# A change to a kernel

A Trainium2 kernel in raw Bass. Each change is traced through the code before it is run; then its result is given, and at the end why.

## The inputs

From the reference program:

~~~python
D_MODEL = 1024
BATCH = 1
SEQ = 512
DEPTH = 1
HG_HEADS = 4
HG_DIM = 128
HG_WIDTH = HG_HEADS * HG_DIM
CHUNK = 64
ATT_Q_HEADS = 8
ATT_KV_HEADS = 2
ATT_HEAD_DIM = 64
ATT_GROUP = ATT_Q_HEADS // ATT_KV_HEADS
ATT_WIDTH = ATT_Q_HEADS * ATT_HEAD_DIM
KV_WIDTH = ATT_KV_HEADS * ATT_HEAD_DIM
WINDOW = 128
BLOCK = 128
NUM_BUCKETS = 32
MAX_DISTANCE = 128
D_FF = 2816
N_MOD = 9
EPS = 1e-6
MIX_WIDTH = HG_WIDTH + ATT_WIDTH
IN_SPLITS = (HG_WIDTH, HG_WIDTH, HG_WIDTH, HG_WIDTH, HG_WIDTH, ATT_WIDTH, KV_WIDTH, KV_WIDTH)
D_IN = sum(IN_SPLITS)
kernel_name = "hybrid_hgrn2_swa_macaron_encoder"
_drawn_inputs = setup_inputs
def setup_inputs(seed: int = 0) -> dict:
    key = jax.random.key(seed)
    ks = jax.random.split(key, 16)
    L, D, F = DEPTH, D_MODEL, D_FF
    nrm = jax.random.normal
    return {
        "x": nrm(ks[0], (BATCH, SEQ, D), jnp.float32),
        "c": nrm(ks[1], (BATCH, D), jnp.float32),
        "w_ada": nrm(ks[2], (L, D, N_MOD * D), jnp.float32) * 0.02,
        "b_ada": nrm(ks[3], (L, N_MOD * D), jnp.float32) * 0.02,
        "norm_g": 1.0 + 0.02 * nrm(ks[4], (L, 3, D), jnp.float32),
        "w_ffn1_in": nrm(ks[5], (L, D, 2 * F), jnp.float32) * D ** -0.5,
        "w_ffn1_out": nrm(ks[6], (L, F, D), jnp.float32) * F ** -0.5,
        "w_ffn2_in": nrm(ks[7], (L, D, 2 * F), jnp.float32) * D ** -0.5,
        "w_ffn2_out": nrm(ks[8], (L, F, D), jnp.float32) * F ** -0.5,
        "w_mix_in": nrm(ks[9], (L, D, D_IN), jnp.float32) * D ** -0.5,
        "w_mix_out": nrm(ks[10], (L, MIX_WIDTH, D), jnp.float32) * MIX_WIDTH ** -0.5,
        "hgrn_lb": nrm(ks[11], (2, L + 1, HG_WIDTH), jnp.float32),
        "hgrn_norm_g": 1.0 + 0.02 * nrm(ks[12], (L, HG_WIDTH), jnp.float32),
        "qk_norm_g": 1.0 + 0.02 * nrm(ks[13], (L, 2, ATT_HEAD_DIM), jnp.float32),
        "attn_sink": 0.5 * nrm(ks[14], (L, ATT_Q_HEADS), jnp.float32),
        "rel_bias": 0.5 * nrm(ks[15], (NUM_BUCKETS, ATT_Q_HEADS), jnp.float32),
    }
def setup_inputs(seed=0):
    import zlib
    import numpy as np
    out = dict(_drawn_inputs(seed))
    spreads = {}
    factors = {'b_ada': 2.725,
     'norm_g': 7.524,
     'hgrn_lb': 4.606,
     'hgrn_norm_g': 8.0,
     'qk_norm_g': 8.0,
     'attn_sink': 8.0,
     'rel_bias': 4.103}
    for name, (base, spread) in spreads.items():
        noise = np.random.default_rng([zlib.crc32(name.encode()), seed]).standard_normal(out[name].shape)
        drawn = base * np.exp(spread * noise) if base else spread * noise
        out[name] = __import__('jax').numpy.asarray(drawn.astype(out[name].dtype))
    for name, factor in factors.items():
        out[name] = (out[name] * factor).astype(out[name].dtype)
    return out
~~~

## The kernel

This version passes the check below. Parts that the changes do not touch are left out, as marked.

~~~python
import math
from contextlib import ExitStack
import concourse.bass as bass
import numpy as np
from concourse import mybir
P = 128
TOK = 512
D = 1024
DT = D // P
TT = TOK // P
FF = 2816
FT = FF // P
FPAIRS = FT // 2
HH = 4
QH, KVH, DH = 8, 2, 64
# ... lines 16 to 20 left out
NB, MAXD = 32, 128
EPS = 1e-6
NEG = -1e30
ROW = 512
BW = 3 * P
# ... lines 26 to 40 left out
Z_AQ, Z_AK, Z_AV, Z_Q, Z_FF, Z_FB, Z_I, Z_G = 0, 4, 5, 6, 10, 14, 18, 22
# ... lines 42 to 49 left out
        half = NB // 2
# ... lines 51 to 68 left out
def build(nc, x, c, w_ada, b_ada, norm_g, w_ffn1_in, w_ffn1_out, w_ffn2_in, w_ffn2_out,
# ... lines 70 to 77 left out
    shear = nc.dram_tensor("bias_shear", [P * (QH * ROW + 1)], f32).ap()
    base = (nc.sbuf_base + 63) // 64 * 64
    top = [base]
    def at(name, shape, dt, offset):
        return nc.alloc_sbuf_tensor_at(name, shape, dt, offset=offset)
    def take(nbytes):
        here = top[0]
        top[0] += (nbytes + 63) // 64 * 64
        return here
    KB = 1024
    TILE = TOK * 4
    xT = at("xT", [P, DT, TOK], f32, take(DT * TILE))
    o_hi = take(DT * TILE)
    o_lo = take(DT * TILE)
# ... lines 92 to 102 stand in the diff
    tot_b = at("tot_b", [P, 1024], f32, o_ada + 16 * KB)
    ident = at("ident", [P, P], f32, take(512))
    ones = at("ones", [P, P], f32, take(512))
    masks = at("masks", [P, LEVELS, P], mybir.dt.uint8, take(1024))
    vec = at("vec", [P, P], f32, take(512))
    modv = at("modv", [P, 9 * DT], f32, take(288))
    cact = at("cact", [P, DT], f32, take(32))
    fac = at("fac", [P, 3, DT], f32, take(96))
# ... lines 111 to 122 left out
    x_nat = at("x_nat", [P, TT, D], f32, region + 64 * KB)
# ... lines 124 to 126 left out
    sq = at("sq", [P, DT, TOK], f32, region)
    tmod = at("tmod", [P, DT, TOK], f32, region + 16 * KB)
    rt = at("rt", [P, TOK], f32, region + 32 * KB)
    rinv = at("rinv", [P, TOK], f32, region + 34 * KB)
# ... lines 131 to 153 left out
    with ctx:
        bank = [ctx.enter_context(nc.psum_tensor(f"bank{i}", [P, TOK], f32)) for i in range(8)]
        def sem(name):
            return ctx.enter_context(nc.semaphore(name))
# ... lines 158 to 164 left out
        raw_ready = [sem("raw_ready0"), sem("raw_ready1")]
        whi_done, wlo_done, stage_done = sem("whi_done"), sem("wlo_done"), sem("stage_done")
        consts_loaded = sem("consts_loaded")
        rows_loaded = sem("rows_loaded")
# ... lines 169 to 186 stand in the diff
        norms = [Norm(r) for r in range(3)]
        x_upd = [sem(f"x_upd{r}") for r in range(3)]
        fac_done = [sem(f"fac_done{r}") for r in range(3)]
        class Ffn:
            def __init__(self, f, n0, w_in, w_out, r):
                self.n0, self.n1, self.r = n0, n0 + 2 * FPAIRS, r
                self.w_in = w_in.rearrange("(k p) m -> p k m", p=P)
# ... lines 194 to 199 stand in the diff
        qk_sqd, qk_ss, qk_rt, qk_rr, qk_bc, qk_n = (sem(n) for n in (
            "qk_sqd", "qk_ss", "qk_rt", "qk_rr", "qk_bc", "qk_n"))
        sel_done = sem("sel_done")
        av_tr, av_cp = sem("av_tr"), sem("av_cp")
        lg_mm, lg_max, lg_neg, lg_exp, lg_snk, lg_den, lg_inv, lg_p = (sem(n) for n in (
            "lg_mm", "lg_max", "lg_neg", "lg_exp", "lg_snk", "lg_den", "lg_inv", "lg_p"))
        p_tr, p_cp, o_mm, o_hid, o_lod = (sem(n) for n in ("p_tr", "p_cp", "o_mm", "o_hid", "o_lod"))
        hg_q, hg_sig, hg_prep, hg_g = sem("hg_q"), sem("hg_sig"), sem("hg_prep"), sem("hg_g")
        hg_qp = sem("hg_qp")
        v_tr, v_act, v_dve = sem("v_tr"), sem("v_act"), sem("v_dve")
# ... lines 210 to 216 left out
        def as_f32(ap):
            return ap.bitcast(f32)
# ... lines 219 to 224 left out
        def unit(u):
            n, j, g = u // QH, u % QH // 2, u % 2
            return n, j, g, j + GRP * g
        UNITS = TT * QH
        def halves(ap, b):
            return ap.rearrange("p (n two b) -> p n two b", two=2, b=b)
# ... lines 231 to 245 stand in the diff
                    sp.dma_start(raw[u][:].rearrange("p (k m) -> p k m", k=DT),
# ... lines 247 to 269 stand in the diff
                    for jj in range(2):
                        for g in range(KVH):
                            col = jj * P + g * DH
                            sp.dma_start(dst[:, :, col:col + DH], wq[:, :, g, 2 * m + jj, :]
                                         ).then_inc(raw_ready[n % 2], 16)
                else:
                    col = 5 * HW_ + AW if m == 2 else (m - 3) * 2 * P
                    sp.dma_start(dst, wmi[:, :, col:col + 2 * P]).then_inc(raw_ready[n % 2], 16)
            for m in range(M_MIXOUT):
                n = N_MIXOUT + m
                slot_free(n)
                dst = raw[n % 2][:].rearrange("p (k m) -> p k m", k=DT)
                wmo = w_mix_out[0][:, 2 * P * m:2 * P * (m + 1)]
                sp.dma_start(dst[:, 0:HH, :], wmo[0:HW_, :].rearrange("(k p) m -> p k m", p=P)
                             ).then_inc(raw_ready[n % 2], 16)
                for g in range(KVH):
# ... lines 286 to 303 stand in the diff
            pool.wait_ge(pool_set, 3)
            nc.gpsimd.memset(relb[NB:NB + 1, :], 1.0).then_inc(pool_set, 1)
# ... lines 306 to 329 stand in the diff
        def _(a):
            sc = nc.scalar
# ... lines 332 to 338 left out
            for half in range(2):
                a.dma_start(rows[R_QKG:R_QKG + 2, half * DH:(half + 1) * DH], qk_norm_g[0]).then_inc(rows_loaded, 16)
            def whi(n, reg=None):
                m = n if reg is None else reg + n
                a.wait_ge(raw_ready[n % 2], raw_value(n) if reg is None else 8 * reg + raw_value(n))
                if n >= 2:
                    a.wait_ge(stage_done, m - 1)
                sc.activation(w_hi[n % 2][:], raw[n % 2][:], ACT.Copy).then_inc(whi_done, 1)
            a.wait_ge(rows_T, 1)
# ... lines 348 to 364 stand in the diff
            def norm_hi(nm):
                for d in range(DT):
                    a.wait_ge(nm.t, d + 1)
                    sc.activation(h_hi[:, d, :], tmod[:, d, :], ACT.Identity,
                                  bias=modv[:, 3 * nm.r * DT + d:3 * nm.r * DT + d + 1]).then_inc(nm.hi, 1)
            norm_stats(norms[0])
            for h in range(QH):
                a.wait_ge(bias_mm, h + 1)
                sc.activation(rowpad[:, h, :], bank[h][:], ACT.Copy).then_inc(rowpad_done, 1)
            a.wait_ge(sink_mm, 1)
            sc.activation(sink_b[:], bank[5][:, 0:QH], ACT.Copy).then_inc(sink_done, 1)
            a.wait_ge(rowpad_done, QH)
            a.dma_start(shear.rearrange("(p e) -> p e", p=P)[:, 0:QH * ROW],
# ... lines 378 to 395 stand in the diff
                with a.Fori(0, (FPAIRS - 3) // 2) as i:
                    for s in range(2):
                        whi(n1 + 2 + s, 2 * i)
                        ahi(2 * i + 2 + s, s)
                if not last:
                    whi(n1 + FPAIRS - 1)
# ... lines 402 to 448 left out
            for u in range(UNITS + 2):
                if u < UNITS:
# ... lines 451 to 453 left out
                    sc.activation(lg[u % 4][:, 0:w * P], lg[u % 4][:, 0:w * P], ACT.Exp,
                                  bias=st[:, 1, u:u + 1], accum_out=st[:, 2, u:u + 1]).then_inc(lg_exp, 1)
                    sc.activation(st[:, 3, u:u + 1], sink_b[:, h:h + 1], ACT.Exp,
                                  bias=st[:, 1, u:u + 1]).then_inc(lg_snk, 1)
# ... lines 458 to 465 left out
            for h in range(HH):
# ... lines 467 to 470 left out
                sc.activation(at1[s][:].rearrange("p s t -> p (s t)"), bank[h][:], ACT.Copy).then_inc(far_act, 1)
# ... lines 472 to 477 left out
            sc.activation(rth[:], bank[4][0:HH, :], ACT.Sqrt, bias=eps_t[0:HH, :], scale=1.0 / P).then_inc(oh_rt, 1)
            for h in range(HH):
                a.wait_ge(oh_m, h + 1)
                sc.activation(h_hi[:, h, :], z[:, Z_Q + h, :], ACT.Copy).then_inc(mx_hi, 1)
            for m in range(M_MIXOUT - 1):
                whi(N_MIXOUT + m + 2)
            norm_stats(norms[2])
# ... lines 485 to 492 stand in the diff
        def _(v):
            ve = nc.vector
            def wlo(n, reg=None):
# ... lines 496 to 516 stand in the diff
                return lb_t[:, i, :].rearrange("p (d h) -> p d h", d=2)
            ve.tensor_tensor(dh(0), l0[:, 0], l0[:, 1], ALU.max).then_inc(lb_dve, 1)
            v.wait_ge(lb_dve, 1)
# ... lines 520 to 559 stand in the diff
            ve.reciprocal(lb_t[:, 0, :], lb_t[:, 5, :]).then_inc(lb_dve, 1)
            v.wait_ge(lb_dve, 5)
# ... lines 562 to 616 stand in the diff
                ve.tensor_copy(z[:, 2 * m + 1, :], bank[2 * (m % 2) + 1][:]).then_inc(z_dve, 1)
                wlo(n + 2)
                if m in (7, 9):
# ... lines 620 to 623 left out
                    for h in range(HH):
                        one, low = omlb[:, d * HH + h:d * HH + h + 1], lbv[:, d * HH + h:d * HH + h + 1]
                        ve.tensor_scalar(z[:, zf + h, :], z[:, zf + h, :], one, None, ALU.mult).then_inc(hg_prep, 1)
                        ve.tensor_scalar(gate[d][:, h, :], gate[d][:, h, :], one, low, ALU.mult, ALU.add
# ... lines 628 to 630 left out
                    ve.tensor_tensor(qp[d][:], zt(Z_Q, HH), gate[d][:], ALU.mult).then_inc(hg_qp, 1)
# ... lines 632 to 638 stand in the diff
            ve.reciprocal(rrq[:], rtq[:]).then_inc(qk_rr, 1)
            for j in range(5):
                v.wait_ge(qk_bc, j + 1)
                v.wait_ge(qg_done, 1)
                g = qg8[:] if j < 4 else vec[:, R_QKG + 1:R_QKG + 2]
                ve.scalar_tensor_tensor(z[:, Z_AQ + j, :], z[:, Z_AQ + j, :], g, bank[2 + j % 2][:],
                                        ALU.mult, ALU.mult).then_inc(qk_n, 1)
# ... lines 646 to 741 left out
            for m in range(M_MIXOUT):
                if m < M_MIXOUT - 1:
                    wlo(N_MIXOUT + m + 2)
                v.wait_ge(stage_done, N_MIXOUT + m + 1)
                for cc in range(2):
                    d = 2 * m + cc
                    ve.scalar_tensor_tensor(xT[:, d, :], bank[2 * (m % 2) + cc][:], gates[:, 1, d:d + 1],
# ... lines 749 to 755 stand in the diff
            def three(out_ap, wh, wl, xh, xl, first, last):
# ... lines 757 to 765 stand in the diff
                ins.then_inc(stage_done, 1)
            pe.wait_ge(consts_loaded, 80)
            pe.wait_ge(rows_loaded, 16 * 7)
            te.transpose(bank[0][:, 0:P], rows[:], ident[:]).then_inc(rows_T, 1)
            pe.wait_ge(x_loaded, 16)
            pe.wait_ge(vec_done, 1)
            for d in range(DT):
# ... lines 773 to 799 stand in the diff
                          start=True, stop=True).then_inc(bias_mm, 1)
            pe.wait_ge(rowpad_done, 6)
# ... lines 802 to 853 stand in the diff
                te.transpose(bank[0][:, t * P:(t + 1) * P], z[:, Z_AV, t * P:(t + 1) * P], ident[:])
            ins = None
            for t in range(TT):
                for h in range(HH):
                    ins = te.transpose(bank[4 + t][:, h * P:(h + 1) * P], z[:, Z_I + h, t * P:(t + 1) * P], ident[:])
                    if t == 0 and h == 0:
                        ins.then_inc(av_tr, 1)
                    if h == HH - 1:
                        ins.then_inc(v_tr, 1)
            pe.wait_ge(qk_sqd, 1)
            for j in range(5):
                ins = te.matmul(bank[1][0:10, :], ind_qk[:, 8 - 2 * j:18 - 2 * j], qk_sq[:, j, :],
# ... lines 866 to 873 left out
            def p_transpose(u):
# ... lines 875 to 878 left out
                for i in range(w):
                    ins = te.transpose(bank[4 + u % 2][:, i * P:(i + 1) * P], lg[u % 4][:, i * P:(i + 1) * P], ident[:])
# ... lines 881 to 958 left out
            def values(h):
                pe.wait_ge(far_act, 2 * (h + 1))
                pe.wait_ge(far_dve, h + 1)
                for t in range(TT):
                    for s in range(TT):
# ... lines 964 to 969 left out
                        ins = te.matmul(bank[h][:, t * P:(t + 1) * P], z[:, Z_I + s, h * P:(h + 1) * P], part,
# ... lines 971 to 978 left out
            for h in range(HH):
                pe.wait_ge(o_sqd, h + 1)
                ins = te.matmul(bank[4][0:HH, :], ind_h[:, 3 - h:7 - h], o_sq[:, h, :],
# ... lines 982 to 985 left out
            for h in range(HH):
                te.matmul(bank[(5, 6, 7, 1)[h]][:], ident[0:HH, h:h + 1].to_broadcast([HH, P]), rrh[:],
                          start=True, stop=True).then_inc(oh_bc, 1)
            pe.wait_ge(mx_lo, HH)
            for m in range(M_MIXOUT):
                n = N_MIXOUT + m
                pe.wait_ge(wlo_done, n + 1)
# ... lines 993 to 1005 stand in the diff
    import numpy as _np
# ... lines 1007 to 1020 left out
~~~

## The check

Each version is built for the chip and then run in the instruction-level simulator with its race detector on. The run must end, and the outputs must be finite and agree with the reference within bounds. A version can fail by a data race, a semaphore race, a deadlock, NaN or inf, wrong values, a read of memory that it has not written, or a refusal by the build. The simulator fills memory that was never written with NaN and refuses most reads of bytes that still belong to an earlier tile.

## Change 1, to the kernel above

~~~diff
--- before.py
+++ after.py
@@ -92,11 +92,15 @@
     h_hi = at("h_hi", [P, DT, TOK], f32r, o_hi)
     h_lo = at("h_lo", [P, DT, TOK], f32r, o_lo)
     raw = [at(f"w_raw{s}", [P, 2048], f32, take(8 * KB)) for s in range(2)]
-    w_hi = [at(f"w_hi{s}", [P, 2048], f32r, take(8 * KB)) for s in range(2)]
-    w_lo = [at(f"w_lo{s}", [P, 2048], f32r, take(8 * KB)) for s in range(2)]
+    o_w_hi0, o_w_hi1, o_w_lo0, o_w_lo1 = (take(8 * KB) for _ in range(4))
+    w_hi = [at(f"w_hi{s}", [P, 2048], f32r, o) for s, o in enumerate((o_w_hi0, o_w_hi1))]
+    w_lo = [at(f"w_lo{s}", [P, 2048], f32r, o) for s, o in enumerate((o_w_lo0, o_w_lo1))]
     o_ada = take(20 * KB)
     ada = [at(f"ada{s}", [P, 2, D], f32, o_ada + s * 8 * KB) for s in range(2)]
     ada_acc = at("ada_acc", [P, D], f32, o_ada + 16 * KB)
+    first_ada = ada + [at(f"ada_first{i}", [P, 2, D], f32, o) for i, o in enumerate(
+        (o_hi, o_hi + 8 * KB, o_lo, o_lo + 8 * KB, o_w_hi1, o_w_lo1))]
+    ada_acc2 = at("ada_acc2", [P, 2, D], f32, o_lo + 8 * KB)
     bias = at("bias", [P, QH, BW], f32, o_ada)
     sel_qk = at("sel_qk", [10, 5, P], f32, o_ada + 12 * KB)
     tot_f = at("tot_f", [P, 1024], f32, o_ada + 12 * KB)
@@ -169,18 +173,21 @@
         x_loaded = sem("x_loaded")
         pool_set = sem("pool_set")
         ada_ready = [sem("ada_ready0"), sem("ada_ready1")]
+        first_ready = ada_ready + [sem(f"ada_first_ready{i}") for i in range(6)]
         acc_step, ada_mm, ada_out = sem("acc_step"), sem("ada_mm"), sem("ada_out")
         rows_T, vec_done, cact_done = sem("rows_T"), sem("vec_done"), sem("cact_done")
-        x_tr, xT_act, xT_dve = sem("x_tr"), sem("xT_act"), sem("xT_dve")
+        x_tr, xT_act = sem("x_tr"), sem("xT_act")
         bias_mm, rowpad_done = sem("bias_mm"), sem("rowpad_done")
         bias_stored, bias_loaded = sem("bias_stored"), sem("bias_loaded")
         sink_mm, sink_done = sem("sink_mm"), sem("sink_done")
         lb_dve, lb_exp, qg_done = sem("lb_dve"), sem("lb_exp"), sem("qg_done")
         out_stored = sem("out_stored")
         y_tr, y_done = sem("y_tr"), sem("y_done")
+        FFN_ORDER = (4, 5, 6, 7, 0, 1, 2, 3)
         class Norm:
             def __init__(self, r):
-                self.r, self.bank = r, bank[(0, 0, 4)[r]]
+                self.r, self.bank = r, bank[(0, 4, 4)[r]]
+                self.order = FFN_ORDER if r == 1 else tuple(range(DT))
                 self.sq, self.ss, self.rt = sem(f"n{r}_sq"), sem(f"n{r}_ss"), sem(f"n{r}_rt")
                 self.rinv, self.t = sem(f"n{r}_rinv"), sem(f"n{r}_t")
                 self.hi, self.lo = sem(f"n{r}_hi"), sem(f"n{r}_lo")
@@ -194,6 +201,7 @@
                 self.w_out = w_out.rearrange("(j t p) m -> p j t m", p=P, t=2)
                 self.silu, self.act = sem(f"f{f}_silu"), sem(f"f{f}_act")
                 self.ahi, self.alo = sem(f"f{f}_ahi"), sem(f"f{f}_alo")
+                self.out = sem(f"f{f}_out")
         ffns = [Ffn(1, N_FFN1, w_ffn1_in[0], w_ffn1_out[0], 0),
                 Ffn(2, N_FFN2, w_ffn2_in[0], w_ffn2_out[0], 2)]
         z_act, z_dve = sem("z_act"), sem("z_dve")
@@ -231,15 +239,30 @@
         block = ctx.enter_context(nc.Block())
         @block.sync
         def _(sp):
+            wa = w_ada[0].rearrange("(k p) m -> p k m", p=P)
+            def load_first(v, kk):
+                j = 1 - v
+                sp.dma_start(first_ada[4 * v + kk][:], wa[:, 2 * kk:2 * kk + 2, j * D:(j + 1) * D]
+                             ).then_inc(first_ready[4 * v + kk], 16)
+            def load_ada(v, kk):
+                sp.wait_ge(acc_step, 8 * v + 2 * (kk - 1))
+                sp.dma_start(ada[kk % 2][:], wa[:, 2 * kk:2 * kk + 2, bass.ds(v * D, D)]
+                             ).then_inc(ada_ready[kk % 2], 16)
             sp.dma_start(ident[:], ident_c.ap()).then_inc(consts_loaded, 16)
+            load_first(0, 0)
+            load_first(0, 1)
+            sp.dma_start(x_nat[:], x[0].rearrange("(t p) d -> p t d", p=P)).then_inc(x_loaded, 16)
+            load_first(0, 2)
+            load_first(0, 3)
             sp.dma_start(sink_r[:], attn_sink).then_inc(consts_loaded, 16)
             sp.dma_start(table[:], table_c.ap()).then_inc(consts_loaded, 16)
             sp.dma_start(masks[:], masks_c.ap()).then_inc(consts_loaded, 16)
             sp.dma_start(relb[0:NB, :], rel_bias).then_inc(consts_loaded, 16)
-            sp.dma_start(x_nat[:], x[0].rearrange("(t p) d -> p t d", p=P)).then_inc(x_loaded, 16)
+            for kk in range(4):
+                load_first(1, kk)
             def slot_free(n):
                 sp.wait_ge(wlo_done, n - 1)
-            def load_ffn(f):
+            def load_ffn(f, with_ada):
                 def load_in(i, u, free=True):
                     if free:
                         slot_free(f.n0 + 2 * i + u)
@@ -247,23 +270,44 @@
                                  f.w_in[:, :, bass.ds(u * FF + i * (2 * P), 2 * P)]).then_inc(raw_ready[u], 16)
                 load_in(0, 0, f.n0 > 0)
                 load_in(0, 1, f.n0 > 0)
-                with sp.Fori(1, FPAIRS) as i:
-                    load_in(i, 0)
-                    load_in(i, 1)
+                if with_ada:
+                    with sp.Fori(0, (FPAIRS - 1) // 2) as i:
+                        for q in range(2):
+                            for u in range(2):
+                                load_ada(i + 2, 2 * q + u)
+                                load_in(2 * i + (q + 1), u)
+                else:
+                    with sp.Fori(1, FPAIRS) as i:
+                        load_in(i, 0)
+                        load_in(i, 1)
                 def load_out(j, s):
-                    slot_free(f.n1 + j)
+                    slot_free(j + f.n1)
                     sp.dma_start(raw[s][:].rearrange("p (t m) -> p t m", t=2),
                                  f.w_out[:, bass.ds(j, 1), :, :].rearrange("p o t m -> p (o t) m")
                                  ).then_inc(raw_ready[s], 16)
                 load_out(0, 0)
-                with sp.Fori(0, (FPAIRS - 1) // 2) as i:
-                    load_out(2 * i + 1, 1)
-                    load_out(2 * i + 2, 0)
-            load_ffn(ffns[0])
+                load_out(1, 1)
+                if with_ada:
+                    with sp.Fori(0, 2) as i:
+                        for q in range(4):
+                            load_ada(i + 7, q)
+                            load_out(4 * i + (2 + q), q % 2)
+                    load_out(FPAIRS - 1, 0)
+                else:
+                    with sp.Fori(1, FPAIRS // 2) as i:
+                        load_out(2 * i, 0)
+                        load_out(2 * i + 1, 1)
+                    load_out(FPAIRS - 1, 0)
+            load_ffn(ffns[0], True)
             wmi = w_mix_in[0].rearrange("(k p) m -> p k m", p=P)
             wq = wmi[:, :, 5 * HW_:5 * HW_ + AW].rearrange("p k (g j d) -> p k g j d", g=KVH, j=GRP)
             for m in range(M_MIXIN):
                 n = N_MIXIN + m
+                if m == 2:
+                    sp.wait_ge(bias_stored, 16)
+                    sp.wait_ge(ada_mm, 8)
+                    sp.dma_start(bias[:], shear[P - 1:P - 1 + P * QH * ROW]
+                                 .rearrange("(p h j) -> p h j", h=QH, j=ROW)[:, :, 0:BW]).then_inc(bias_loaded, 16)
                 slot_free(n)
                 dst = raw[n % 2][:].rearrange("p (k m) -> p k m", k=DT)
                 if m < 2:
@@ -286,18 +330,14 @@
                     src = wmo[HW_ + g * GRP * DH:HW_ + (g + 1) * GRP * DH, :]
                     sp.dma_start(dst[g * DH:(g + 1) * DH, HH:DT, :],
                                  src.rearrange("(j d) m -> d j m", d=DH)).then_inc(raw_ready[n % 2], 16)
-            load_ffn(ffns[1])
-            for half in range(2):
-                sp.wait_ge(y_done, 4 * (half + 1))
+            load_ffn(ffns[1], False)
+            for q, half in enumerate((1, 0)):
+                sp.wait_ge(y_done, 4 * (q + 1))
                 sp.dma_start(out[0].rearrange("(t p) d -> p t d", p=P)[:, :, half * 512:(half + 1) * 512],
                              y[:, :, half * 512:(half + 1) * 512]).then_inc(out_stored, 16)
             sp.wait_ge(out_stored, 32)
         @block.gpsimd
         def _(pool):
-            wa = w_ada[0].rearrange("(k p) m -> p k m", p=P)
-            def load_ada(j, kk):
-                pool.dma_start(ada[kk % 2][:], wa[:, 2 * kk:2 * kk + 2, bass.ds(j * D, D)]
-                               ).then_inc(ada_ready[kk % 2], 16)
             nc.gpsimd.memset(rows[:], 0.0).then_inc(pool_set, 1)
             nc.gpsimd.memset(ones[:], 1.0).then_inc(pool_set, 1)
             nc.gpsimd.memset(eps_t[:], EPS).then_inc(pool_set, 1)
@@ -306,24 +346,11 @@
             pool.wait_ge(pool_set, 4)
             nc.gpsimd.memset(ind_qk[:], 0.0).then_inc(pool_set, 1)
             nc.gpsimd.memset(ind_h[:], 0.0).then_inc(pool_set, 1)
-            load_ada(0, 0)
-            load_ada(0, 1)
             pool.wait_ge(pool_set, 6)
             nc.gpsimd.memset(ind_qk[0:DH, 8:9], 1.0).then_inc(pool_set, 1)
             nc.gpsimd.memset(ind_qk[DH:P, 9:10], 1.0).then_inc(pool_set, 1)
             pool.wait_ge(pool_set, 8)
             nc.gpsimd.memset(ind_h[:, 3:4], 1.0).then_inc(pool_set, 1)
-            for kk in range(2, 4):
-                pool.wait_ge(acc_step, 2 * (kk - 1))
-                load_ada(0, kk)
-            with pool.Fori(1, 9) as j:
-                for kk in range(4):
-                    pool.wait_ge(acc_step, 8 * j + 2 * (kk - 1))
-                    load_ada(j, kk)
-            pool.wait_ge(bias_stored, 16)
-            pool.wait_ge(ada_mm, 9)
-            pool.dma_start(bias[:], shear[P - 1:P - 1 + P * QH * ROW]
-                           .rearrange("(p h j) -> p h j", h=QH, j=ROW)[:, :, 0:BW]).then_inc(bias_loaded, 16)
             pool.wait_ge(lg_mm, UNITS)
             nc.gpsimd.memset(a_diag[:], 0.0).then_inc(a_zero, 1)
         @block.scalar
@@ -348,17 +375,12 @@
             sc.activation(vec[:], bank[0][:, 0:P], ACT.Copy).then_inc(vec_done, 1)
             a.wait_ge(vec_done, 1)
             sc.activation(cact[:], vec[:, R_C:R_C + DT], ACT.Silu).then_inc(cact_done, 1)
-            whi(0)
-            whi(1)
-            for d in range(0, DT, 2):
+            for d in range(DT):
                 a.wait_ge(x_tr, d + 1)
                 sc.activation(xT[:, d, :], bank[d][:], ACT.Copy).then_inc(xT_act, 1)
             def norm_stats(nm):
-                for d in range(DT):
-                    if nm.r:
-                        a.wait_ge(x_upd[nm.r - 1], d + 1)
-                    else:
-                        a.wait_ge(xT_dve if d % 2 else xT_act, d // 2 + 1)
+                for q, d in enumerate(nm.order):
+                    a.wait_ge(x_upd[nm.r - 1] if nm.r else xT_act, q + 1)
                     sc.activation(sq[:, d, :], xT[:, d, :], ACT.Square).then_inc(nm.sq, 1)
                 a.wait_ge(nm.ss, 1)
                 sc.activation(rt[:], nm.bank[:], ACT.Sqrt, bias=eps_t[:], scale=1.0 / D).then_inc(nm.rt, 1)
@@ -378,18 +400,22 @@
                         rowpad[:].rearrange("p h j -> p (h j)")).then_inc(bias_stored, 16)
             a.wait_ge(lb_dve, 3)
             sc.activation(lb_t[:, 3:5, :], lb_t[:, 1:3, :], ACT.Exp).then_inc(lb_exp, 1)
+            whi(0)
             norm_hi(norms[0])
+            a.wait_ge(acc_step, 16)
+            whi(1)
             a.wait_ge(bias_stored, 16)
             def ffn_act(f, last):
+                a.sem_inc(f.silu, 1)
                 with a.Fori(0, FPAIRS) as i:
                     whi(f.n0 + 2, 2 * i)
-                    a.wait_ge(f.act, i)
+                    a.wait_ge(f.act, i + 1)
                     sc.activation(sil[:, 0, :], bank[0][:], ACT.Silu)
                     sc.activation(sil[:, 1, :], bank[1][:], ACT.Silu).then_inc(f.silu, 1)
                     whi(f.n0 + 3, 2 * i)
                 def ahi(j, s):
                     sc.activation(a_hi[s][:], act[:, bass.ds(2 * j, 2), :], ACT.Copy).then_inc(f.ahi, 1)
-                a.wait_ge(f.act, FPAIRS)
+                a.wait_ge(f.act, FPAIRS + 1)
                 ahi(0, 0)
                 ahi(1, 1)
                 n1 = f.n1
@@ -485,8 +511,8 @@
             norm_hi(norms[2])
             whi(N_FFN2 + 1)
             ffn_act(ffns[1], True)
-            for d in range(DT):
-                a.wait_ge(y_tr, d + 1)
+            for q, d in enumerate(FFN_ORDER):
+                a.wait_ge(y_tr, q + 1)
                 sc.activation(y[:, :, d * P:(d + 1) * P], bank[d][:].rearrange("p (t q) -> p t q", q=P),
                               ACT.Copy).then_inc(y_done, 1)
         @block.vector
@@ -496,21 +522,22 @@
                 v.wait_ge(whi_done, n + 1 if reg is None else reg + (n + 1))
                 ve.tensor_tensor(w_lo[n % 2][:], raw[n % 2][:], as_f32(w_hi[n % 2][:]), ALU.subtract
                                  ).then_inc(wlo_done, 1)
-            def ada_chunk(j, kk):
-                v.wait_ge(ada_ready[kk % 2], 32 * j + (16 * (kk // 2) + 16))
+            def ada_chunk(vec_no, kk, acc, chunk=None):
+                if chunk is None:
+                    chunk = ada[kk % 2]
+                    v.wait_ge(ada_ready[kk % 2], 32 * vec_no + (16 * (kk // 2) - 32))
                 for t in range(2):
                     k = 2 * kk + t
                     if k == 0:
-                        ins = ve.tensor_scalar(ada_acc[:], ada[0][:, 0, :], cact[:, 0:1], None, ALU.mult)
+                        ins = ve.tensor_scalar(acc, chunk[:, 0, :], cact[:, 0:1], None, ALU.mult)
                     else:
-                        v.wait_ge(acc_step, 8 * j + k)
-                        ins = ve.scalar_tensor_tensor(ada_acc[:], ada[kk % 2][:, t, :], cact[:, k:k + 1],
-                                                      ada_acc[:], ALU.mult, ALU.add)
+                        v.wait_ge(acc_step, 8 * vec_no + k)
+                        ins = ve.scalar_tensor_tensor(acc, chunk[:, t, :], cact[:, k:k + 1], acc, ALU.mult, ALU.add)
                     ins.then_inc(acc_step, 1)
-            def ada_finish(j):
-                v.wait_ge(ada_mm, j + 1)
-                ve.tensor_tensor(modv[:, bass.ds(j * DT, DT)], bank[4][:, 0:DT], vec[:, bass.ds(j * DT, DT)],
-                                 ALU.add).then_inc(ada_out, 1)
+            def ada_finish(vec_no, j, n=1):
+                v.wait_ge(ada_mm, vec_no + 1)
+                ve.tensor_tensor(modv[:, bass.ds(j * DT, n * DT)], bank[3 + n][:, 0:n * DT],
+                                 vec[:, bass.ds(j * DT, n * DT)], ALU.add).then_inc(ada_out, 1)
             v.wait_ge(cact_done, 1)
             l0 = vec[:, R_LB:R_LB + 16].rearrange("p (d l h) -> p l d h", d=2, l=2)
             def dh(i):
@@ -520,40 +547,53 @@
             ve.tensor_tensor(dh(1), l0[:, 0], dh(0), ALU.subtract).then_inc(lb_dve, 1)
             ve.tensor_tensor(dh(2), l0[:, 1], dh(0), ALU.subtract).then_inc(lb_dve, 1)
             ve.tensor_scalar(qg8[:], vec[:, R_QKG:R_QKG + 1], DH ** -0.5, None, ALU.mult).then_inc(qg_done, 1)
-            for j in range(2):
-                for kk in range(4):
-                    ada_chunk(j, kk)
-                if j == 0:
-                    for d in range(1, DT, 2):
-                        v.wait_ge(x_tr, d + 1)
-                        ve.tensor_copy(xT[:, d, :], bank[d][:]).then_inc(xT_dve, 1)
-                ada_finish(j)
-            wlo(0)
-            wlo(1)
             def factor(r, vectors):
                 v.wait_ge(ada_out, vectors)
                 ve.scalar_tensor_tensor(fac[:, r, :], modv[:, (3 * r + 1) * DT:(3 * r + 2) * DT], 1.0,
                                         vec[:, R_NORMG + r * DT:R_NORMG + (r + 1) * DT], ALU.add, ALU.mult
                                         ).then_inc(fac_done[r], 1)
             def branch_gate(r):
-                v.wait_ge(ada_out, 9)
                 ve.tensor_scalar(gates[:, r, :], modv[:, (3 * r + 2) * DT:(3 * r + 3) * DT],
                                  1.0 if r == 1 else 0.5, None, ALU.mult).then_inc(fac_done[r], 1)
-            def norm_dve(nm):
+            def norm_root(nm):
                 v.wait_ge(nm.rt, 1)
                 ve.reciprocal(rinv[:], rt[:]).then_inc(nm.rinv, 1)
                 v.wait_ge(nm.rinv, 1)
                 v.wait_ge(fac_done[nm.r], 1)
+            def norm_t(nm, d):
+                ve.scalar_tensor_tensor(tmod[:, d, :], xT[:, d, :], fac[:, nm.r, d:d + 1], rinv[:],
+                                        ALU.mult, ALU.mult).then_inc(nm.t, 1)
+            def norm_lo(nm, d):
+                v.wait_ge(nm.hi, d + 1)
+                ve.scalar_tensor_tensor(h_lo[:, d, :], tmod[:, d, :],
+                                        modv[:, 3 * nm.r * DT + d:3 * nm.r * DT + d + 1],
+                                        as_f32(h_hi[:, d, :]), ALU.add, ALU.subtract).then_inc(nm.lo, 1)
+            def norm_dve(nm):
+                norm_root(nm)
+                norm_t(nm, 0)
+                norm_t(nm, 1)
                 for d in range(DT):
-                    ve.scalar_tensor_tensor(tmod[:, d, :], xT[:, d, :], fac[:, nm.r, d:d + 1], rinv[:],
-                                            ALU.mult, ALU.mult).then_inc(nm.t, 1)
-                for d in range(DT):
-                    v.wait_ge(nm.hi, d + 1)
-                    ve.scalar_tensor_tensor(h_lo[:, d, :], tmod[:, d, :],
-                                            modv[:, 3 * nm.r * DT + d:3 * nm.r * DT + d + 1],
-                                            as_f32(h_hi[:, d, :]), ALU.add, ALU.subtract).then_inc(nm.lo, 1)
-            factor(0, 2)
-            norm_dve(norms[0])
+                    norm_lo(nm, d)
+                    if d + 2 < DT:
+                        norm_t(nm, d + 2)
+            for kk in range(4):
+                v.wait_ge(first_ready[kk], 16)
+                ada_chunk(0, kk, ada_acc[:], first_ada[kk])
+            ada_finish(0, 1)
+            factor(0, 1)
+            for kk in range(4):
+                v.wait_ge(first_ready[4 + kk], 16)
+                ada_chunk(1, kk, ada_acc[:], first_ada[4 + kk])
+                if kk == 1:
+                    norm_root(norms[0])
+                if kk >= 1:
+                    for d in range((0, 0, 2, 5)[kk], (0, 2, 5, 8)[kk]):
+                        norm_t(norms[0], d)
+            ada_finish(1, 0)
+            wlo(0)
+            for d in range(DT):
+                norm_lo(norms[0], d)
+            wlo(1)
             v.wait_ge(lb_exp, 1)
             ve.tensor_tensor(lb_t[:, 5, :], lb_t[:, 3, :], lb_t[:, 4, :], ALU.add).then_inc(lb_dve, 1)
             v.wait_ge(lb_dve, 4)
@@ -562,55 +602,78 @@
             ve.tensor_tensor(lbv, lb_t[:, 3, :], lb_t[:, 0, :], ALU.mult).then_inc(lb_dve, 1)
             v.wait_ge(lb_dve, 6)
             ve.tensor_scalar(omlb, lbv, -1.0, 1.0, ALU.mult, ALU.add).then_inc(lb_dve, 1)
-            def ffn_dve(f, n_ada, last):
-                def pair(i, with_ada):
+            def ffn_dve(f, with_ada, last):
+                v.sem_inc(f.act, 1)
+                def pair(i, vec_no=None, q=0):
                     wlo(f.n0 + 2, 2 * i)
-                    if with_ada:
-                        ada_chunk(i + 2, 0)
-                        ada_chunk(i + 2, 1)
-                    v.wait_ge(f.silu, i + 1)
+                    if vec_no is not None:
+                        ada_chunk(vec_no, 2 * q, ada_acc[:])
+                    v.wait_ge(f.silu, i + 2)
                     v.wait_ge(stage_done, 2 * i + (f.n0 + 2))
                     for cc in range(2):
                         ins = ve.tensor_tensor(act[:, bass.ds(2 * i + cc, 1), :].rearrange("p o t -> p (o t)"),
                                                sil[:, cc, :], bank[2 + cc][:], ALU.mult)
                     ins.then_inc(f.act, 1)
                     wlo(f.n0 + 3, 2 * i)
-                    if with_ada:
-                        ada_chunk(i + 2, 2)
-                        ada_chunk(i + 2, 3)
-                        ada_finish(i + 2)
-                if n_ada:
-                    with v.Fori(0, n_ada) as i:
-                        pair(i, True)
-                with v.Fori(n_ada, FPAIRS) as i:
-                    pair(i, False)
+                    if vec_no is not None:
+                        ada_chunk(vec_no, 2 * q + 1, ada_acc[:])
+                if with_ada:
+                    with v.Fori(0, (FPAIRS - 1) // 2) as i:
+                        pair(2 * i, i + 2, 0)
+                        pair(2 * i + 1, i + 2, 1)
+                        ada_finish(i + 2, i + 2)
+                    pair(FPAIRS - 1)
+                else:
+                    with v.Fori(0, FPAIRS) as i:
+                        pair(i)
                 def alo(j, s):
                     v.wait_ge(f.ahi, j + 1)
                     ve.tensor_tensor(a_lo[s][:], act[:, bass.ds(2 * j, 2), :], as_f32(a_hi[s][:]), ALU.subtract
                                      ).then_inc(f.alo, 1)
                 alo(0, 0)
                 alo(1, 1)
-                with v.Fori(0, (FPAIRS - 3) // 2) as i:
-                    for s in range(2):
-                        wlo(f.n1 + 2 + s, 2 * i)
-                        alo(2 * i + 2 + s, s)
+                if with_ada:
+                    with v.Fori(0, 2) as i:
+                        for q in range(4):
+                            wlo(f.n1 + 2 + q, 4 * i)
+                            alo(4 * i + (2 + q), q % 2)
+                            ada_chunk(i + 7, q, ada_acc2[:, bass.ds(i, 1), :].rearrange("p o m -> p (o m)"))
+                else:
+                    with v.Fori(0, (FPAIRS - 3) // 2) as i:
+                        for s in range(2):
+                            wlo(f.n1 + 2 + s, 2 * i)
+                            alo(2 * i + 2 + s, s)
                 wlo(f.n1 + FPAIRS - 1)
                 alo(FPAIRS - 1, 0)
                 if not last:
                     wlo(f.n1 + FPAIRS)
-                if n_ada:
+                if with_ada:
+                    v.wait_ge(ada_out, 7)
                     branch_gate(0)
-                    for r in (1, 2):
-                        factor(r, 9)
-                        branch_gate(r)
-                v.wait_ge(stage_done, f.n1 + FPAIRS)
+                    factor(1, 7)
+                    branch_gate(1)
                 v.wait_ge(fac_done[f.r], 2)
-                for d in range(DT):
+                for q, d in enumerate(FFN_ORDER):
+                    if q < DT - 1:
+                        v.wait_ge(f.out, q + 1)
+                    else:
+                        v.wait_ge(stage_done, f.n1 + FPAIRS)
                     ve.scalar_tensor_tensor(xT[:, d, :], bank[d][:], gates[:, f.r, d:d + 1], xT[:, d, :],
                                             ALU.mult, ALU.add).then_inc(x_upd[f.r], 1)
-            ffn_dve(ffns[0], 7, False)
-            norm_dve(norms[1])
+            ffn_dve(ffns[0], True, False)
+            norm_root(norms[1])
+            norm_t(norms[1], 0)
+            norm_t(norms[1], 1)
+            for d in range(DT):
+                if d == 4:
+                    v.wait_ge(ada_mm, 8)
+                norm_lo(norms[1], d)
+                if d + 2 < DT:
+                    norm_t(norms[1], d + 2)
             wlo(N_MIXIN + 1)
+            ada_finish(7, 7, 2)
+            factor(2, 8)
+            branch_gate(2)
             for m in range(M_MIXIN):
                 n = N_MIXIN + m
                 v.wait_ge(stage_done, n + 1)
@@ -632,7 +695,7 @@
             v.wait_ge(v_tr, TT)
             for t in range(1, TT, 2):
                 ve.tensor_copy(z[:, Z_I + t, :], bank[4 + t][:]).then_inc(v_dve, 1)
-            v.wait_ge(ada_mm, 9)
+            v.wait_ge(ada_mm, 8)
             ve.tensor_copy(sel_qk[:].rearrange("p j (g d) -> p (j g) d", g=2),
                            ident[0:10, 0:10].unsqueeze(2).to_broadcast([10, 10, DH])).then_inc(sel_done, 1)
             v.wait_ge(qk_rt, 1)
@@ -749,7 +812,7 @@
                                             xT[:, d, :], ALU.mult, ALU.add).then_inc(x_upd[1], 1)
             norm_dve(norms[2])
             wlo(N_FFN2 + 1)
-            ffn_dve(ffns[1], 0, True)
+            ffn_dve(ffns[1], False, True)
         @block.tensor
         def _(pe):
             te = nc.tensor
@@ -757,9 +820,11 @@
                 te.matmul(out_ap, wh, xh, start=first, stop=False)
                 te.matmul(out_ap, wh, xl, start=False, stop=False)
                 return te.matmul(out_ap, wl, xh, start=False, stop=last)
-            def stage_k8(s, banks):
+            def stage_k8(s, banks, h_ready=None):
                 for cc in range(2):
                     for k in range(DT):
+                        if h_ready is not None and cc == 0:
+                            pe.wait_ge(h_ready, k + 1)
                         col = k * 2 * P + cc * P
                         ins = three(banks[cc][:], w_hi[s][:, col:col + P], w_lo[s][:, col:col + P],
                                     h_hi[:, k, :], h_lo[:, k, :], k == 0, k == DT - 1)
@@ -773,27 +838,28 @@
                 for t in range(TT):
                     ins = te.transpose(bank[d][:, t * P:(t + 1) * P], x_nat[:, t, d * P:(d + 1) * P], ident[:])
                 ins.then_inc(x_tr, 1)
-            def ada_sum(j):
-                pe.wait_ge(acc_step, 8 * j + 8)
-                pe.wait_ge(ada_out, j)
+            def ada_sum(vec_no):
+                pe.wait_ge(acc_step, 8 * vec_no + 8)
+                if not (isinstance(vec_no, int) and vec_no == 0):
+                    pe.wait_ge(ada_out, vec_no)
                 for t in range(DT):
                     ins = te.matmul(bank[4][:, t:t + 1], ada_acc[:, t * P:(t + 1) * P], ones[:, 0:1],
                                     start=True, stop=True)
                 ins.then_inc(ada_mm, 1)
             pe.wait_ge(pool_set, 9)
-            pe.wait_ge(xT_act, 3)
+            def norm_sum(nm, q):
+                pe.wait_ge(nm.sq, q + 1)
+                ins = te.matmul(nm.bank[:], ones[:], sq[:, nm.order[q], :], start=(q == 0), stop=(q == DT - 1))
+                if q == DT - 1:
+                    ins.then_inc(nm.ss, 1)
+            for q in range(DT):
+                norm_sum(norms[0], q)
+            pe.wait_ge(xT_act, 5)
             ada_sum(0)
-            def norm_sum(nm):
-                for d in range(DT):
-                    pe.wait_ge(nm.sq, d + 1)
-                    ins = te.matmul(nm.bank[:], ones[:], sq[:, d, :], start=(d == 0), stop=(d == DT - 1))
-                ins.then_inc(nm.ss, 1)
-            norm_sum(norms[0])
             for h in range(QH):
                 if h == 0:
                     pe.wait_ge(norms[0].rt, 1)
-                    pe.wait_ge(xT_act, 4)
-                    pe.wait_ge(xT_dve, 4)
+                    pe.wait_ge(xT_act, DT)
                 if h == 4:
                     pe.wait_ge(ada_out, 1)
                 te.matmul(bank[h][:], relb[:, h:h + 1].to_broadcast([NB + 1, P]), table[:],
@@ -802,52 +868,70 @@
             te.matmul(bank[5][:, 0:QH], ones[0:1, :], sink_r[:], start=True, stop=True).then_inc(sink_mm, 1)
             ada_sum(1)
             pe.wait_ge(rowpad_done, QH)
-            def ffn_pe(f, n_ada):
-                pe.wait_ge(norms[f.r].lo, DT)
-                def pair(i, with_ada):
+            def ffn_pe(f, with_ada, between):
+                def pair(i):
                     pe.wait_ge(wlo_done, 2 * i + (f.n0 + 1))
-                    pe.wait_ge(f.silu, i)
+                    pe.wait_ge(f.silu, i + 1)
                     stage_k8(0, (bank[0], bank[1]))
+                    up(i)
+                def up(i):
                     pe.wait_ge(wlo_done, 2 * i + (f.n0 + 2))
-                    pe.wait_ge(f.act, i)
+                    pe.wait_ge(f.act, i + 1)
                     stage_k8(1, (bank[2], bank[3]))
-                    if with_ada:
+                pe.wait_ge(wlo_done, f.n0 + 1)
+                pe.wait_ge(f.silu, 1)
+                stage_k8(0, (bank[0], bank[1]), norms[f.r].lo)
+                up(0)
+                if with_ada:
+                    pair(1)
+                    ada_sum(2)
+                    with pe.Fori(1, (FPAIRS - 1) // 2) as i:
+                        pair(2 * i)
+                        pair(2 * i + 1)
                         ada_sum(i + 2)
-                if n_ada:
-                    with pe.Fori(0, n_ada) as i:
-                        pair(i, True)
-                with pe.Fori(n_ada, FPAIRS) as i:
-                    pair(i, False)
-                if n_ada:
-                    pe.wait_ge(ada_out, 9)
+                    pair(FPAIRS - 1)
+                    pe.wait_ge(ada_out, 7)
+                else:
+                    with pe.Fori(1, FPAIRS) as i:
+                        pair(i)
                 def out_stage(j, s, first=False, last=False):
                     pe.wait_ge(wlo_done, j + (f.n1 + 1))
                     pe.wait_ge(f.alo, j + 1)
-                    for d in (4, 5, 6, 7, 0, 1, 2, 3):
+                    for q, d in enumerate(FFN_ORDER):
                         if first and d == 0:
-                            pe.wait_ge(f.silu, FPAIRS)
-                            pe.wait_ge(f.act, FPAIRS)
+                            pe.wait_ge(f.silu, FPAIRS + 1)
+                            pe.wait_ge(f.act, FPAIRS + 1)
                         for t in range(2):
                             col = t * D + d * P
                             ins = three(bank[d][:], w_hi[s][:, col:col + P], w_lo[s][:, col:col + P],
                                         a_hi[s][:, t, :], a_lo[s][:, t, :], first and t == 0, last and t == 1)
-                    ins.then_inc(stage_done, 1)
+                        if q == DT - 1:
+                            ins.then_inc(stage_done, 1)
+                        elif last:
+                            ins.then_inc(f.out, 1)
+                        if last and q >= 3:
+                            between(q - 3)
                 out_stage(0, 0, first=True)
                 with pe.Fori(0, (FPAIRS - 3) // 2) as i:
                     out_stage(2 * i + 1, 1)
                     out_stage(2 * i + 2, 0)
                 out_stage(FPAIRS - 2, 1)
                 out_stage(FPAIRS - 1, 0, last=True)
-            ffn_pe(ffns[0], 7)
-            norm_sum(norms[1])
-            pe.wait_ge(norms[1].lo, DT)
+                for q in range(DT - 3, DT):
+                    between(q)
+            ffn_pe(ffns[0], True, lambda q: norm_sum(norms[1], q))
+            pe.wait_ge(acc_step, 72)
+            for t in range(2 * DT):
+                ins = te.matmul(bank[5][:, t:t + 1], ada_acc2[:, t // DT, t % DT * P:(t % DT + 1) * P], ones[:, 0:1],
+                                start=True, stop=True)
+            ins.then_inc(ada_mm, 1)
             for m in range(M_MIXIN):
                 n = N_MIXIN + m
                 pe.wait_ge(wlo_done, n + 1)
                 if m >= 2:
                     pe.wait_ge(z_act, m - 1)
                     pe.wait_ge(z_dve, m - 1)
-                stage_k8(n % 2, (bank[2 * (m % 2)], bank[2 * (m % 2) + 1]))
+                stage_k8(n % 2, (bank[2 * (m % 2)], bank[2 * (m % 2) + 1]), norms[1].lo if m == 0 else None)
             pe.wait_ge(z_act, M_MIXIN)
             pe.wait_ge(z_dve, M_MIXIN)
             for t in range(TT):
@@ -993,13 +1077,18 @@
                 if m >= 2:
                     pe.wait_ge(x_upd[1], 2 * (m - 1))
                 stage_k8(n % 2, (bank[2 * (m % 2)], bank[2 * (m % 2) + 1]))
-            norm_sum(norms[2])
-            ffn_pe(ffns[1], 0)
-            for d in range(DT):
-                pe.wait_ge(x_upd[2], d + 1)
+                if m:
+                    norm_sum(norms[2], 2 * m - 2)
+                    norm_sum(norms[2], 2 * m - 1)
+            norm_sum(norms[2], DT - 2)
+            norm_sum(norms[2], DT - 1)
+            def output(q):
+                d = FFN_ORDER[q]
+                pe.wait_ge(x_upd[2], q + 1)
                 for t in range(TT):
                     ins = te.transpose(bank[d][:, t * P:(t + 1) * P], xT[:, d, t * P:(t + 1) * P], ident[:])
                 ins.then_inc(y_tr, 1)
+            ffn_pe(ffns[1], False, output)
 _INS = ["x", "c", "w_ada", "b_ada", "norm_g", "w_ffn1_in", "w_ffn1_out", "w_ffn2_in", "w_ffn2_out",
         "w_mix_in", "w_mix_out", "hgrn_lb", "hgrn_norm_g", "qk_norm_g", "attn_sink", "rel_bias"]
 def kernel(**inputs):
~~~

### Trace

1. The diff, hunk by hunk.
   - Buffers: `w_hi`/`w_lo` get named offsets. `first_ada` aliases `ada0`, `ada1`, both halves of `h_hi` and of `h_lo`, `w_hi1` and `w_lo1`. `ada_acc2` aliases the upper half of `h_lo`.
   - Semaphores: `first_ready` (six new), `f.out` added, `xT_dve` dropped. `norms[1]` moves to bank 4 with `FFN_ORDER`.
   - Sync queue: it takes all `w_ada` loads and the `bias` load; the gpsimd queue loses them.
   - Scalar: eight `xT` copies, `norm_stats` by `nm.order`, `whi(0)`, `norm_hi(norms[0])`, a wait on `acc_step` 16, `whi(1)`. `silu` and `act` counts shift by one.
   - Vector: `ada_chunk`/`ada_finish` take a vector number; `norm_dve` is split; vector j=1 comes first, then j=0. The FFN loops are restructured.
   - Tensor: `stage_k8` gets `h_ready`; `ada_sum`, `norm_sum` and `between` move; vectors 7 and 8 are summed into bank 5.

2. Aliased first loads. `h_hi` is DT*TOK*4 = 16 KB, so `o_hi` and `o_hi + 8 * KB` hold one 8 KB chunk each; `h_lo` likewise. With `j = 1 - v`, vector number 0 is j=1 (scale) in `ada0`, `ada1` and `h_hi`; number 1 is j=0 (shift) in `h_lo`, `w_hi1` and `w_lo1`. Does `norm_hi(norms[0])` overwrite chunks 2 and 3 too soon? Its `nm.t` comes after `ada_finish(0, 1)`, which waits `ada_mm` 1, itself after `acc_step` 8. The chunks are consumed by then. `whi(1)` waits `acc_step` 16, which covers `w_hi1`; `wlo(1)` comes after that on `whi_done`.

3. Ring counts. `load_ada(2, 0)` waits `acc_step` 8*2-2 = 14; `ada0` was last used by vector 0, finished at 2. `load_ada(3, 0)` waits 22, the end of v=2, kk=2. Vector 2's first chunk waits `ada_ready[0]` 32*2+16*0-32 = 32: 16 from the first load, 16 from this one. Vector 8, kk=3 waits 256+16-32 = 240; `ada_ready[1]` has 1+7*2 = 15 increments of 16, namely 240. The counts agree.

4. Mean squares and transposes. All eight `xT` copies are on scalar, each after `x_tr`; `norm_stats` waits `xT_act` q+1. `norm_sum(norms[0], 0)` writes bank 0 only after `sq` 1, after the copy of bank 0. `ada_sum(0)` writes bank 4 after `xT_act` 5, which is bank 4's copy. The bias matmuls wait `rt` 1 and `xT_act` 8, and at h=4 also `ada_out` 1. Nothing fails there.

5. Who orders the shift of the first norm? Scalar reads it in the unchanged lines
   `a.wait_ge(nm.t, d + 1)` and `bias=modv[:, 3 * nm.r * DT + d:...]`,
   which for r=0 are columns 0 to 7 of `modv`. Those columns are written by `ada_finish(1, 0)`: `modv[:, bass.ds(j * DT, n * DT)]` with j=0. Before the change `factor(0, 2)` waited `ada_out` 2 ahead of every `nm.t`, so `nm.t` implied both vectors. Now the call is `factor(0, 1)`, after vector number 0, which is j=1.

6. Running vector by hand: `ada_finish(0, 1)` writes columns 8 to 15 and raises `ada_out` to 1. `factor(0, 1)` reads those columns, so the scale is sound. Then for number 1: kk=1 runs `norm_root` and `norm_t` for d 0 and 1; kk=2 for d 2 to 4; kk=3 for d 5 to 7. `nm.t` is thus 8 before `ada_finish(1, 0)` begins its wait for `ada_mm` 2. No `nm.t` value follows the write of columns 0 to 7.

7. Could another scalar wait cover it? In front of `norm_hi(norms[0])` the printed scalar waits are: `rows_T` 1, `vec_done` 1, `x_tr` to 8, `xT_act`, `ss`, `bias_mm` to 8, `sink_mm` 1, `rowpad_done` 8, `lb_dve` 3, and `raw_ready` in `whi(0)`. The bias matmul at h=4 waits `ada_out` 1, which is vector 0 only. `sink_mm` is issued before `ada_sum(1)`. The loads of `raw[0]` are issued without any wait. `lb_dve` 3 comes before any ada work. The wait for `acc_step` 16 stands after `norm_hi`, and even it would not imply `ada_out` 2. So no chain leads from the write to scalar's read; the reverse order is not enforced either, since `ada_finish(1, 0)` waits only `ada_mm` 2.

8. Is it also exposed on vector? `norm_lo` for d=0 reads the same columns after `wlo(0)`, waiting only `nm.hi`; no wait on `ada_out` 2 stands between. The Trainium skill warns, on the vector engine page, that the drain does not make a same-engine read-after-write safe without a semaphore, though it measured one intervening op as enough, and `wlo(0)` intervenes. The scalar access is a firm fault.

9. Which way would timing fall? After `rt`, scalar does eight rowpad copies, the sink copy, an exp and `whi(0)`, while vector does the remaining chunks of vector 1 and eight `norm_t`. Either may come first. If scalar comes first, it reads columns nobody has written, which hold NaN; if second, the values happen to be right, but nothing orders the pair.

10. Remaining places, briefly. `f.silu` and `f.act` start at 1 by `sem_inc`, and all their waits are shifted by one. In FFN1, vectors 2 to 6 go through i=0..4, giving `ada_out` 7 and `ada_mm` 7; the bank 5 sum gives `ada_mm` 8 after `acc_step` 72. It follows `between(7)`, whose `sq` 8 means all `x_upd`, so bank 5 is free. `ada_acc2` covers `h_lo` d 4 to 7, written after the last pair; `norm_lo` at d=4 waits `ada_mm` 8. `norms[1]`'s shift j=3 is covered by `factor(1, 7)`, and `norms[2]`'s shift j=6 too. FFN1's last `between` calls wait `sq`, each in turn after `x_upd`. These close. Slot waits in left-out lines do not decide the verdict.

11. Weighing: one fault, the unordered scalar read of `modv[:, 0:8]` against vector's write in `ada_finish(1, 0)`. It exists on every schedule as a missing order, while NaN or an unwritten read needs scalar to arrive first. The forecast is that the race detector reports that pair.

Verdict before the run: it fails with a data race (chance of passing: 5 in 100).

### Result

The version read memory that it had not written, or went out of bounds.

~~~text
RuntimeError: Attempt to read data for sbuf tensor modv_76 (id: 33) accessed memory that's uninitialized
~~~

## Trying a fix

Steps 5 to 7 found it: the message's `modv_76` is `modv`, whose columns 0 to 7 `norm_hi(norms[0])` reads before `ada_finish(1, 0)`. Scalar must wait `ada_out` 2, which also covers step 8. Separately, `norm_sum` at `m` 1 blocks `stage_done` `N_MIXOUT + 3`; its sums move later.

~~~diff
--- before.py
+++ after.py
@@ -402,4 +402,5 @@
             sc.activation(lb_t[:, 3:5, :], lb_t[:, 1:3, :], ACT.Exp).then_inc(lb_exp, 1)
             whi(0)
+            a.wait_ge(ada_out, 2)
             norm_hi(norms[0])
             a.wait_ge(acc_step, 16)
@@ -1078,7 +1079,7 @@
                     pe.wait_ge(x_upd[1], 2 * (m - 1))
                 stage_k8(n % 2, (bank[2 * (m % 2)], bank[2 * (m % 2) + 1]))
-                if m:
-                    norm_sum(norms[2], 2 * m - 2)
-                    norm_sum(norms[2], 2 * m - 1)
+                if m > 1:
+                    for q in range(2 * m - 2 if m > 2 else 0, 2 * m):
+                        norm_sum(norms[2], q)
             norm_sum(norms[2], DT - 2)
             norm_sum(norms[2], DT - 1)
~~~

`ada_out` 2 needs `ada_mm` 2, hence nothing of `norm_hi`; `whi(0)` stays ahead, so no cycle arises, and `nm.hi` passes the order on to `norm_lo`. Scalar runs `whi(N_MIXOUT + 4)` before `norm_stats(norms[2])`, so tensor must issue stage `m` 2 before its first wait on `sq`; the new range does that and keeps all eight sums. The left-out placement of `y`, `a_hi` and `a_lo` against the earlier `sq` and output writes is the main risk. Chance of passing: 77 in 100.

The patched version passed the check.

The run confirms that the two edits together pass the check; neither was tested alone, so the deadlock stays a finding from the code, and the patched version was not run on a chip. Both edits cure: scalar's wait orders the shift, and tensor issues stage `m` 2 before its first `sq` wait. Sums 0 and 1 no longer stand between stages `m` 1 and `m` 2, a place where, by the code, they could not finish. Scalar's squares, placed between its `whi` calls, are another place to mend.

## Why change 1 failed

The rule comes from the code and the message: the waits or explicit drains in front of a read must together imply the write of every operand that it reads. In the earlier kernel `factor(0, 2)` protected these lines, since it held back every `nm.t` until both vectors were out. The Trainium skill's architecture page says engines synchronize only through semaphores, so a chip could also take stale bytes as the bias (not run).

For the second edit the rule is one of queue order: an engine may not wait for a count that another engine raises only after a wait for the first engine's later work. `norm_stats(norms[2])` used to meet its sums after all the mix-out stages.

The trace in hindsight. Steps 5 to 7 found the cause; step 11 ranked its outcome wrongly. Step 9 left the arrival order open ("Either may come first"), yet step 11 assumed the race report would come before an unwritten read. The check itself refuses a read of unwritten memory, and `modv` had no earlier writer for those columns. Vector still had to await `ada_mm` 2 after its last `norm_t`, while scalar's `norm_hi` itself waited only for `nm.t` 1, so an unwritten read deserved the first place.

Step 11's "one fault" is also false by the code: step 1 only names the moved `norm_sum`, and no step traces the final tensor hunk. At `m` 1 its `norm_sum(norms[2], 2 * m - 2)` waits for `sq` 1, which scalar raises only after its last mix-out `whi`, and that waits for a stage tensor issues later: a deadlock (not run on its own). The patched version removes it by starting the sums at `m` 2. The vector exposure in step 8 is gone there too, through `nm.hi`.

To carry over. When a change splits work that one semaphore used to cover, recheck on every waiting engine whether that count, or another wait in front of the read, still implies each operand it reads, bias columns included. When one engine's sums move into a loop, check that their producers on the other engine are not queued behind that loop's later stages.
